# A change to a kernel

A Trainium2 kernel in raw Bass. Each change is traced through the code before it is run; then its result is given, and at the end why.

## The inputs

From the reference program:

~~~python
D_MODEL = 1024
BATCH = 1
SEQ = 512
DEPTH = 1
DEC_BATCH = 8
DEC_SEQ = 8
PAST_LEN = 4096
PAGE_SIZE = 128
N_META = 16
D_LRU = 1024
LRU_BLOCKS = 16
LRU_BW = D_LRU // LRU_BLOCKS
LRU_CONV = 4
LRU_C = 8.0
ML_HEADS = 4
D_ML = 1024
ML_DH = D_ML // ML_HEADS
MLSTM_CHUNK = 64
D_FF = 2816
FFN_CONV = 3
N_IN = D_LRU + 4 * D_ML + 2 * ML_HEADS + 2 * D_MODEL
EPS = 1e-6
kernel_name = "hawk_mlstm_parallel_gated_convffn_step"
~~~

The reference program's inputs, by name, type and shape:

~~~text
x_prompt: float32 [1, 512, 1024]
x_sample: float32 [8, 8, 1024]
state_lru_conv: float32 [1, 8, 3, 1024]
state_lru_h: float32 [1, 8, 1024]
state_mlstm_C: float32 [1, 8, 4, 256, 256]
state_mlstm_n: float32 [1, 8, 4, 256]
state_mlstm_m: float32 [1, 8, 4]
state_ffn_conv: float32 [1, 8, 2, 5632]
meta_tokens: float32 [16, 1024]
norm1_g: float32 [1, 1024]
w_in: float32 [1, 1024, 7176]
b_in: float32 [1, 7176]
lru_conv_w: float32 [1, 4, 1024]
lru_conv_b: float32 [1, 1024]
lru_w_r: float32 [1, 16, 64, 64]
lru_b_r: float32 [1, 1024]
lru_w_i: float32 [1, 16, 64, 64]
lru_b_i: float32 [1, 1024]
lru_lambda: float32 [1, 1024]
mlstm_head_g: float32 [1, 1024]
w_branch_a: float32 [1, 1024, 1024]
w_branch_b: float32 [1, 1024, 1024]
w_out: float32 [1, 1024, 1024]
norm2_g: float32 [1, 1024]
w_up: float32 [1, 1024, 5632]
ffn_conv_w: float32 [1, 3, 5632]
ffn_conv_b: float32 [1, 5632]
w_down: float32 [1, 2816, 1024]
final_g: float32 [1024]
~~~

## The kernel

This version passes the check below. Parts that the changes do not touch are left out, as marked.

~~~python
import numpy as np
import concourse.bass as bass
from concourse import mybir
from contextlib import ExitStack
F32 = mybir.dt.float32
F32R = mybir.dt.float32r
ALU = mybir.AluOpType
ACT = mybir.ActivationFunctionType
AX = mybir.AxisListType
ds = bass.ds
D = 1024
P = 128
KT = D // P
SEQ, META = 512, 16
TP = SEQ + META
NB, LS = 8, 8
T = TP + NB * LS
M0 = META - 2
HALF = M0 + 2 * P
BEGIN = 512 - HALF
HALF_D = T // 2
TD = T - META
# ... lines 23 to 48 left out
NROW = 15
# ... lines 50 to 54 left out
B_WB = B_GB + 8
B_OUT = B_WB + 8
B_FFN = B_OUT + 8
# ... lines 58 to 102 left out
def his(h, what, c=0):
    if c == 0:
        return 11 * h + ("values", "probs").index(what) + 1
    return 11 * h + 3 * c + ("state", "probs", "queries").index(what)
def lows(h, what, c=0):
    if c == 0:
        return 15 * h + ("values", "probs", "keys").index(what) + 1
    return 15 * h + 4 * c + ("state", "probs", "keys", "queries").index(what)
# ... lines 111 to 116 left out
T_WB = T_NEXT
T_OUT = T_WB + 8
T_FFN = T_OUT + 8
FC_SET = P // 18
FC = -(-UPT // FC_SET)
TB = 4 * T
# ... lines 123 to 132 left out
QK = KT // 2
QN = QK * P
QT = (TD + 2) // 2 + 1
QS = T - QT - M0
UH_F = SEQ + UP0 - QS
GROUP, LAG, GROUPS = 4, 5, 6
# ... lines 139 to 144 left out
def weight_order():
    for i in range(NPAIR):
# ... lines 147 to 152 left out
        yield "T1", i
        yield "B21", i
        yield "T2", i
        if d:
            yield "D", d[0], d[1] + 1
        yield "B22", i
# ... lines 159 to 173 left out
QUARTER = {"B11": 0, "B21": 1, "T1": 2, "B22": 3, "T3": 4}
X_FIRST = {"B11": 1, "T3": 2}
X_LATER = {"T1": 1, "B21": 2, "T2": 3, "B22": 4, "T4": 5}
def x_count(op, k):
    return 2 * k + X_FIRST[op] if op in X_FIRST else 2 * QK + 5 * k + X_LATER[op]
# ... lines 179 to 204 left out
def weight_sum_order():
    yield "T3", 0
    yield "T1", 0
    yield "T2", 0
    yield "T4", 0
    for i in range(NPAIR + 1):
# ... lines 211 to 214 left out
        if i + 1 < NPAIR:
            yield "T1", i + 1
        if i + 1 < NPAIR:
            yield "T2", i + 1
# ... lines 219 to 269 left out
def hybrid_layer(nc, a, o):
    w_in, b_in = a["w_in"][0], a["b_in"][0]
    ctx = ExitStack()
    with ctx:
        base = 16512
        def sb(name, shape, off, dt=F32):
            return nc.alloc_sbuf_tensor_at(name, shape, dt, offset=base + off)
        def sem(name):
            return ctx.enter_context(nc.semaphore(name))
        o_a = 6 * SLOT
        o_c = o_a + 16 * TB + LINE
        o_b = o_c + 8 * TB
        o_h = o_b + 8 * TB
        o_p = o_h + 85568
        SB_HEAD = 6 * TB + 10272 + 640
# ... lines 285 to 298 left out
        x_scaled = [sb(f"x_scaled{i}", [P, D], o_b + 4 * D * i if i < TT - 1 else o_h + SB_HEAD) for i in range(TT)]
        resid = sb("resid", [P, 8, T], o_b)
        x_raw = sb("x_raw", [P, 8, T], o_c)
        assert 4 * D * (TT - 1) <= 7 * TB
        x_tok = sb("x_tok", [P, TT, D], o_h)
        SB = SB_HEAD
        gate_w = sb("gate_w", [P, KT, 32], o_h + 4 * D * TT)
        gate_sel = sb("gate_sel", [P, GATE_W], o_h + 4 * D * TT + 128 * KT)
        rms_rows = sb("rms_rows", [TT, P], o_h + 4 * D * TT + 128 * KT + 256)
        assert 4 * D * TT + 128 * KT + 256 + 4 * P <= SB
        def head_slot(name, shape, off):
            return [sb(f"{name}{s}", shape, o_h + SB * s + off) for s in range(2)]
        q = head_slot("q", [P, 2, T], 0)
        k = head_slot("k", [P, 2, TW], 2 * TB)
        so = head_slot("sig_o", [P, 2, T], 2 * TB + 8 * TW)
        kt = head_slot("k_tok", [P, TT, DH], 4 * TB + 8 * TW)
        vt = head_slot("v_tok", [P, TT, VE], 4 * TB + 8 * TW + 5120)
        vl = [sb(f"v_lo{s}", [P, TT, VE], o_h + SB * s + 4 * TB + 8 * TW + 5120, F32R) for s in range(2)]
        assert 4 * TB + 8 * TW + 5120 + 4 * TT * VE <= SB
        r = o_h + 2 * SB
        rows = sb("rows", [P, NROW, P], r)
        u = sb("u", [P, 8, UW], o_h + SB)
        hh = sb("hh", [P, 8, T], o_h + SB, F32R)
        bd = [sb("lru_w_r", [P, 8, P], o_h + SB + 32 * UW), sb("lru_w_i", [P, 8, P], o_p + 512 * NROW + 1024)]
# ... lines 323 to 326 left out
        th = [sb("lru_tanh0", [P, UN], o_b + 6 * TB), sb("lru_tanh1", [P, UN], r + 40 * UN)]
        us = [sb("uc_swapped0", [P, UN], o_h + 2 * TB + 8 * TW), sb("uc_swapped1", [P, UN], o_h)]
# ... lines 329 to 333 left out
        cs = sb("c_sample", [P, 4, 2, DH], r + 2 * TB)
        cp0 = sb("c_prompt0", [P, 2, VE], r + 2 * TB + 8192)
        e1 = r + 2 * TB + 10272
        wt1 = sb("w_t1", [P, TW], e1 + TB)
        nt = sb("num_tok", [P, TT, VW], e1 + TB + 4 * TW)
        assert 2 * TB + 10272 + TB + 4 * TW + 4 * TT * VW <= 25152
# ... lines 340 to 342 left out
        assert 32320 + TB + 2 * SB <= 85568
        late = sb("c_late", [P, 2, 2, DH], o_h + 8 * TB)
        def state(h, idx):
            if idx < 4:
                return cs[:, idx]
            if idx < 6 and h + 1 == HEADS:
                return late[:, idx - 4]
            spare = hb[:, idx + 2] if idx < 6 else vf[:, idx - 6]
            return spare[:, 0:2 * DH].rearrange("p (i v) -> p i v", v=DH)
        end = [SLOT * n + 4 * (D if n < 2 else KT * WS) for n in range(6)]
        qn = sb("q_n", [P, 2, P], end[0])
        pt = sb("p_t", [P, P], end[1])
        nsq = sb("num_sq", [P, DH], end[1] + 512)
        kw = [sb(f"k_w{s}", [P, DH], end[2 + s]) for s in range(3)]
        kh = [sb(f"k_hi{s}", [P, DH], end[2 + s], F32R) for s in range(3)]
        pl = sb("p_lo", [P, P], end[1], F32R)
        ph = sb("p_hi", [P, P], o_h + 2 * SB, F32R)
        ql = sb("q_lo", [P, 2, T], o_h + 2 * SB, F32R)
        spill_at = o_c + SPILL[0] * TB
        vh = sb("v_hi", [P, 4, VE], spill_at, F32R)
        ch = sb("c_hi", [P, 2, VE], spill_at + 4128, F32R)
        cl = sb("c_lo", [P, 2, VE], spill_at + 6208, F32R)
        kl = sb("k_lo", [P, DH], spill_at + 8288, F32R)
        qh = [sb(f"q_hi{n}", [P, 2, P], spill_at + 9312 + 1024 * n, F32R) for n in range(2)]
        assert 9312 + 2048 <= (SPILL[2] - SPILL[0]) * TB
        n_rows = sb("n_rows", [72, P], end[0] + 1024)
        mask = sb("mask", [P, 2, P], end[5])
        gbs = sb("sig_gb", [P, 8, T], o_h)
# ... lines 371 to 379 stand in the diff
        rbc = sb("rstd", [P, T - M0], o_p + 512 * NROW + 1024 + 1024 + 8 * TW + 1312 - 1024)
        fout = sb("f_out", [18 * FC_SET, FC, P], o_c + 3 * TB)
        gh = [sb(f"gh{s}", [P, GROUP, TD], o_h + SB + LINE - 96 + 8 * GROUP * TD * s, F32R) for s in range(2)]
        gl = [sb(f"gl{s}", [P, GROUP, TD], o_h + SB + LINE - 96 + 8 * GROUP * TD * s + 4 * GROUP * TD, F32R) for s in range(2)]
        f_ring = 8 * QK * WS
        ring_at = [o_h + 63200 + f_ring * s if s < 4 else f_ring * (s - 4) for s in range(RING)]
        fhi = [sb(f"f_hi{s}", [P, QK * WS], ring_at[s], F32R) for s in range(RING)]
        flo = [sb(f"f_lo{s}", [P, QK * WS], ring_at[s] + 4 * QK * WS, F32R) for s in range(RING)]
        r = f_ring * (RING - 4)
        up = sb("up", [P, 2, UW_F], r)
        r += 8 * UW_F
        s_one, s_two, s_five = sb("sum_one", [P, QT], r), sb("sum_two", [P, QT], r + 1184), sb("part_five", [P, QT], r + 2 * 1184)
        r += 3 * 1184
        val_taps = sb("val_taps", [P, CV_N + 4], r)
        r += 4 * CV_N + 32
        later_sum = {op: sb(f"weight_sum_{op}", [P, QN], r + 4 * QN * n) for n, op in enumerate(("T2", "T4"))}
        r += 8 * QN + 1760
        dst = [sb(f"d_stage{s}", [P, QN], r + 4 * QN * s) for s in range(2)]
        r += 8 * QN
        x_ops = ("B11", "T3", "B21", "T1", "T2", "T4", "B22")
        x_at = [r + 4 * QK * QT * n for n in range(12)] + [o_h + 40 * QN, o_p + 512 * NROW + 1024]
# ... lines 401 to 406 stand in the diff
        gate_in_w = stage[:, 0, D + 296:D + 296 + 8 * KT].rearrange("p (k c) -> p k c", c=8)
        gate_z = sb("gate_z", [P, T], o_b + 7 * TB)
        def by_halves(ap):
            return ap.rearrange("p (h t) -> p h t", h=2)
        def gate_rows_of(ap, j):
            return bass.AP(ap.tensor, ap.offset + 32 * j, [ap.ap[0], [HEADS, 2], [1, HEADS]])
        def spaced(w):
            return w[:, 0:KT * WS].rearrange("p (k m) -> p k m", m=WS)[:, :, 0:P]
        def packed(ap):
            return ap.rearrange("p (k m) -> p k m", m=P)
        def piece(key):
            if key[0] == "D":
                return dst[DOWN_AT[key] % 2][:, 0:P * group_size(key[1])]
            if key[0] in ("T2", "T4"):
                return later_sum[key[0]][:, :] if key[1] else fst[0][:, ("T2", "T4").index(key[0])]
            return fst[key[1] % 2][:, QUARTER[key[0]]]
        def blocks_of(key):
            return group_size(key[1]) if key[0] == "D" else QK
        def in_blocks(w, key):
            kn = blocks_of(key)
            return w[:, 0:kn * WS].rearrange("p (k m) -> p k m", m=WS)[:, :, 0:P]
        FIN = META + TW
        fsq = [sb("fin_sum", [P, FIN], o_fin), sb("fin_sq0", [P, FIN], o_fin + 4 * FIN), sb("fin_sq1", [P, FIN], o_fin + 8 * FIN)]
        facc, f7 = fsq[0], sb("fin_last", [P, FIN], o_fin + 12 * FIN)
        y = sb("y", [P, TT, D], o_fin + 16 * FIN)
        y_blocks = [sb(f"y_blocks{n}", [P, TD], o_fin + 16 * FIN + 4 * D * TT + 4 * TD * n) for n in range(3)]
        assert o_fin + 16 * FIN + 4 * D * TT + 12 * TD <= o_c + 3 * TB
# ... lines 434 to 450 left out
        rinv = misc[:, 88:93]
        gbias = misc[0:HEADS, 112:114]
        mst = misc[0:HEADS, 120:128]
        mout = misc[0:HEADS, 128:137]
        gT = misc[:, 208:208 + 4 * TT]
        guard = misc[:, 228:228 + 4 * TT]
        nss, ng, rtok = misc[:, 144:149], misc[:, 152:157], misc[:, 160:165]
        wsum = misc[:, 168:170]
        ntmp = misc[:, 172:172 + 2 * NB].rearrange("p (b i) -> p b i", i=2)
        adram = nc.dram_tensor("decay_rows", [HEADS, TW], F32, kind="Internal").ap()
        xdram = nc.dram_tensor("x_turned", [P, 8 * T], F32, kind="Internal").ap()
        rdram = nc.dram_tensor("rms_rows", [TW], F32, kind="Internal").ap()
        hdram = nc.dram_tensor("head_rows", [DH, TW], F32, kind="Internal").ap()
        kdram, vdram = (nc.dram_tensor(n_, [TW, DH], F32, kind="Internal").ap() for n_ in ("key_rows", "value_rows"))
        mdram = nc.dram_tensor("merged_rows", [P, SPILL[2] - SPILL[0], T - M0], F32, kind="Internal").ap()
        ydram = nc.dram_tensor("out_rows", [TD, D], F32, kind="Internal").ap()
        edram = nc.dram_tensor("inter_rows", [HEADS, T], F32, kind="Internal").ap()
        ring = ctx.enter_context(nc.psum_tensor("ring", [P, 2, 2, 512], F32))
        bank = ctx.enter_context(nc.psum_tensor("bank", [P, 4, 512], F32))
        wide = [ring[:, s].rearrange("p h t -> p (h t)") for s in range(2)]
        def X(n):
            return bank[:, n % 2, 272:272 + P]
        def Y(n):
            return bank[:, n % 2, 0:VE]
        def NU(n):
            return bank[:, n % 2, 400:432]
        ZP = bank[:, 2:4, 0:VE]
# ... lines 478 to 483 stand in the diff
            return z[:, 512 - HALF_D + t0:512 - HALF_D + t1]
        def of_first(z, t0=0, t1=T):
            return z[:, SPLIT + t0:SPLIT + t1]
        def ring_bank(n):
            return ring[:, n % 4 // 2, n % 2]
        def turned(n):
            if n < 8:
                return ring_bank(n // 2)[:, SPLIT * (n % 2):SPLIT * (n % 2) + SPLIT]
            return ring_bank(n)[:, 0:T - SPLIT]
        def first_z(g):
            return bank2(g)[:, SPLIT - BEGIN:] if g < RAW else wide[(T_U + g) % 2]
        def halves(m0):
            return (m0, HALF), (HALF, T)
        pool_ = bank[:, :, :].rearrange("p h t -> p (h t)")
        cv = (val_taps[:, 0:CV_N], pool_[:, 0:CV_N])
        sample_product = pool_[:, CV_N:CV_N + TD - SEQ]
        acc_a = (bank[:, 2, 0:QT], bank[:, 3, 0:QT])
        acc_b, acc_c = ring[:, 0, 0, 0:QT], ring[:, 0, 1, 0:QT]
        def acc(i, op):
            return {"B21": acc_b, "T1": acc_c, "B22": acc_c}[op] if op in ("B21", "T1", "B22") else acc_a[i % 2]
        def down_out(g, m):
            if g < GROUPS - 2:
                return wide[1]
            return (wide[1], wide[0], bank2(1), wide[1], wide[0], bank2(1), wide[0], wide[1])[m]
        late_ring = wide
        def final(i):
            return bank[:, i, 0:2 * P] if i < 4 else late_ring[1][:, 0:2 * P]
# ... lines 511 to 524 left out
        rms_done, x_sq = sem("rms_done"), sem("x_sq")
# ... lines 526 to 552 left out
        xsq_done, sq_added, x2_hi, x2_lo, x2_sum = (
            sem("xsq_done"), sem("sq_added"), sem("x2_hi"), sem("x2_lo"), sem("x2_sum"))
# ... lines 555 to 575 left out
        def _(sp):
# ... lines 577 to 591 left out
            def load_tile(dst, sems, i):
# ... lines 593 to 595 left out
                elif i < TT - 1:
# ... lines 597 to 647 left out
            def main_load(g):
# ... lines 649 to 653 left out
                elif g < 24:
# ... lines 655 to 727 left out
            def spill(f0, f1):
                sp.wait_ge(tile_evicted, T_WA + f1)
                sp.dma_start(mdram[:, f0 - SPILL[0]:f1 - SPILL[0]], merged[:, f0:f1, M0:]
# ... lines 731 to 764 left out
            for h in range(HEADS):
                for n in range(2 if h else 3, 8):
                    if h and n == 3:
                        store_heads(h - 1)
                    elif h and n == 4:
# ... lines 770 to 788 left out
                if h + 1 == HEADS:
                    sp.wait_ge(x_spill, 48)
                    sp.dma_start(merged[:, SPILL[0]:SPILL[2], M0:], mdram).then_inc(x_spill, 16)
# ... lines 792 to 821 left out
                if i == 2:
                    sp.dma_start(rrow[:, :], rdram.rearrange("(o t) -> o t", o=1)[:, 0:T].to_broadcast([P, T])
                                 ).then_inc(x2_in, 16)
            sp.wait_ge(act_once, ACT_ONCE["n_ready"])
            sp.dma_start(o["p_mlstm_n"].rearrange("l b h (i p) -> (l b h i) p", p=P), n_rows[0:8, :]).then_inc(n_out, 16)
            sp.dma_start(o["s_mlstm_n"].rearrange("l b h (i p) -> (l b h i) p", p=P), n_rows[8:72, :]).then_inc(n_out, 16)
            w_up, w_down = a["w_up"][0], a["w_down"][0]
            def load_pair(i):
                if i >= 2:
                    if i == 2:
                        sp.wait_ge(piece_split, split_done("T4", 0))
                    sp.wait_ge(piece_split, split_done("T3", i - 2))
                    sp.wait_ge(t_done, WEIGHT_SUM["T4", i - 2])
                for q0, c0 in ((0, P * i), (2, FF + P * i)):
                    sp.dma_start(fst[i % 2][:, q0:q0 + 2].rearrange("p q (k m) -> p (q k) m", m=P),
                                 w_up.rearrange("(k p) m -> p k m", p=P)[:, :, c0:c0 + P]).then_inc(pair_loaded[i % 2], 16)
            def load_down(g, m):
                n = DOWN_AT["D", g, m]
                if n >= 2:
                    sp.wait_ge(piece_split, split_done(*DOWN[n - 2]))
                sp.dma_start(dst[n % 2][:, 0:P * group_size(g)].rearrange("p (k m) -> p k m", m=P),
                             w_down.rearrange("(k p) m -> p k m", p=P)[:, GROUP * g:GROUP * g + group_size(g), P * m:P * m + P]
                             ).then_inc(d_loaded[n % 2], 16)
            for f in range(8):
                if f == 4:
                    sp.wait_ge(m_done, 8)
                    load_pair(0)
# ... lines 849 to 856 stand in the diff
                if d:
                    load_down(*d)
                if i + 1 < NPAIR:
                    load_pair(i + 1)
                if d:
                    load_down(d[0], d[1] + 1)
            sp.wait_ge(n_out, 32)
            for key in DOWN[FINAL:]:
                load_down(key[1], key[2])
            def fc_store(j):
                def blocks(rows_):
                    c = rows_.rearrange("r (ft c) -> r ft c", c=P)
                    return c[:, j:UPT:FC_SET]
                n, r0 = len(range(j, UPT, FC_SET)), 18 * j
                sp.dma_start(blocks(o["p_ffn_conv"][0, 0]), fout[r0:r0 + 2, 0:n]).then_inc(f_out, 16)
                sp.dma_start(blocks(o["s_ffn_conv"][0].rearrange("b j c -> (b j) c")), fout[r0 + 2:r0 + 18, 0:n]
                             ).then_inc(f_out, 16)
            def store_feature(m):
                sp.wait_ge(y_turned, m + 1)
                for a_ in range(4):
                    d0 = P * m + 32 * a_
                    sp.dma_start(ydram.rearrange("(b t) d -> t b d", t=32)[:, :, d0:d0 + 32],
                                 y_blocks[m % 3][32 * a_:32 * a_ + 32, :].rearrange("p (b f) -> p b f", f=32)
                                 ).then_inc(y_stored[m % 3], 16)
            for m in range(4):
                store_feature(m)
            sp.wait_ge(act_once, ACT_ONCE["fc_evicted"])
# ... lines 884 to 904 left out
        def _(pool):
# ... lines 906 to 963 left out
            st(pool.memset(q[0][:, :, 0:M0], 0.0))
# ... lines 965 to 977 left out
        def _(act):
            st = Chain(act, act_step)
            def hi(b, slot, n, t, loaded):
                act.wait_ge(w_loaded[slot], loaded)
                if t is not None:
                    act.wait_ge(tile_done, t)
                act.activation(spaced(whi[:, slot]), packed(stage[:, slot, 0:n]), ACT.Copy).then_inc(w_hi, 1)
            def loads_of(b):
                return 16 * ((b + 1) // 2)
# ... lines 987 to 1011 left out
            def rms_of(i):
                n = P if i < TT - 1 else LAST
                if i in (1, 2):
                    act.wait_ge(x_sq, i)
# ... lines 1016 to 1047 left out
            hi(1, 1, D, None, 16)
# ... lines 1049 to 1051 left out
            hi(2, 0, D, None, loads_of(2))
# ... lines 1053 to 1063 left out
            act.wait_ge(w_loaded[1], loads_of(3))
# ... lines 1065 to 1074 left out
            act.activation(rms_rows[:, :], bank[0:TT, 0, 0:P], ACT.Copy).then_inc(act_once, 1)
# ... lines 1076 to 1080 left out
            def lru_sigmoids(p):
# ... lines 1082 to 1088 left out
                st(act.activation(hu(rg[:, :]), bank[:, 0:2, 0:UH], ACT.Sigmoid, bias=cols[:, C_BR + p:C_BR + p + 1]))
                act.activation(hu(ig_[p % 2][:, :]), bank[:, 2:4, 0:UH], ACT.Sigmoid, bias=cols[:, C_BI + p:C_BI + p + 1]
# ... lines 1091 to 1130 left out
            def main_hi(g):
                b = B_U + g + 2
                hi(b, b % 2, D, main_tile(g) + 1, loads_of(b))
            def project_hi(n):
                b, t = B_HEAD + n, TILES["proj", n // 8, n % 8]
                hi(b + 1, (b + 1) % 2, D, t, loads_of(b + 1))
            def project(n):
# ... lines 1138 to 1140 left out
                if h == HEADS:
# ... lines 1142 to 1144 left out
                    elif jj == 4:
                        act.wait_ge(head_done, 2 * (HEADS - 1))
                    evict(t, gbs[:, jj, M0:], of(z, M0), ACT.Sigmoid, bias=cols[:, C_BGB + jj:C_BGB + jj + 1])
# ... lines 1148 to 1159 left out
                elif part == 0:
                    evict(t, dst[:, j, M0:], of(z, M0), ACT.Identity, scale=1.0 / 16, bias=qb[:, 2 * h + j:2 * h + j + 1])
                else:
                    evict(t, dst[:, j, M0:], of(z, M0), ACT.Sigmoid, bias=bias)
# ... lines 1164 to 1172 left out
            def gate_evict():
                act.wait_ge(gate_rows_in, 48)
                act.wait_ge(pe_once, PE_ONCE["gate_summed"])
                st(act.activation(by_halves(gs[:, 0, :]), bank[0:HEADS, 2:4, 0:T // 2], ACT.Identity, bias=gbias[:, 0:1]))
                act.activation(by_halves(gs[:, 1, :]), bank[32:32 + HEADS, 2:4, 0:T // 2], ACT.Copy
# ... lines 1178 to 1180 left out
            hi(4, 0, D, T_U + 2, loads_of(4))
            act.wait_ge(rates, 1)
            act.activation(lam[0], lam[0], ACT.Exp, scale=-1.0).then_inc(act_once, 1)
            hi(5, 1, D, T_U + 1, loads_of(5))
            act.wait_ge(pe_once, PE_ONCE["gate_psum"])
            act.activation(by_halves(gate_z[:, :]), bank[:, 2:4, 0:T // 2], ACT.Copy).then_inc(act_once, 1)
            for g in range(RAW, 31):
# ... lines 1188 to 1195 left out
                elif g < 16:
# ... lines 1197 to 1199 left out
                    evict(t, merged[:, f, M0:], of(wide[t % 2], M0), ACT.Sigmoid, bias=cols[:, C_BGA + f:C_BGA + f + 1])
                elif g < 24:
                    project(g - 16)
                elif g == 24:
                    act.wait_ge(pe_once, PE_ONCE["lc_done"])
                    st(act.activation(conv_out[:, :], bank2(0)[0:27, :], ACT.Copy))
                    act.activation(h_out[:, :], bank2(1)[0:72, 0:P], ACT.Copy).then_inc(act_once, 1)
            act.wait_ge(pe_once, PE_ONCE["gt_done"])
            act.activation(guard, bank[:, 3, 0:4 * TT], ACT.Exp, scale=-1.0).then_inc(act_once, 1)
# ... lines 1209 to 1217 left out
            def hb_split(f):
                act.activation(xh[:, f, M0:], hb[:, f, M0:], ACT.Copy).then_inc(hb_hi, 1)
# ... lines 1220 to 1239 left out
            for h in range(HEADS):
                for n in range(8):
                    if n == 0:
                        prob_hi(h, 0)
                    elif n < 4:
# ... lines 1245 to 1266 left out
            hi(B_WB + 1, (B_WB + 1) % 2, D, T_WB, loads_of(B_WB + 1))
            def wb_pair(i):
                for j in range(2):
                    f = 2 * i + j
                    if not isinstance(i, int) or f:
                        hi(B_WB + f + 1, (B_WB + j + 1) % 2, D, T_WB + f, 16 * i + loads_of(B_WB + j + 1))
                    act.wait_ge(m_done, f + 1)
                    past()
                    act.activation(flat(mh[:, ds(f, 1), M0:]), flat(merged[:, ds(f, 1), M0:]), ACT.Copy).then_inc(m_hi, 1)
            wb_pair(0)
            act.wait_ge(pe_once, PE_ONCE["n_turned"])
            act.activation(n_rows[:, :], by[0:72, 0:P], ACT.Copy).then_inc(act_once, 1)
            wb_pair(1)
            with act.Fori(2, 4) as i:
                wb_pair(i)
            def piece_hi(n):
                key = PIECES[n]
                op, i = key[0], key[1]
                if op == "D":
                    d = DOWN_AT[key]
                    act.wait_ge(d_loaded[d % 2], 16 * (d // 2 + 1))
                elif op[0] == "T":
                    act.wait_ge(t_done, WEIGHT_SUM[op, i])
                else:
                    act.wait_ge(pair_loaded[i % 2], pair_in(i))
                if n >= RING:
                    act.wait_ge(tile_done, unit_done(*PIECES[n - RING]))
                act.activation(in_blocks(fhi[n % RING], key), packed(piece(key)), ACT.Copy).then_inc(piece_rounded, 1)
            def ahead(*key):
                if UNIT[key] + RING < len(PIECES):
                    piece_hi(UNIT[key] + RING)
            def gain(f):
                return cols[:, C_N2 + f:C_N2 + f + 1]
# ... lines 1300 to 1309 stand in the diff
                    x_high("B11", k_, one, f)
                    act.activation(xsum[:, k_], two, ACT.Copy, scale=gain(f))
                    act.wait_ge(x2_sum, f + 1)
                    x_high("T3", k_, xdiff[:, :], f)
                else:
                    n = QK + 3 * k_
                    act.wait_ge(x2_sum, n + 1)
                    x_high("T1", k_, xsum[:, k_])
                    x_high("B21", k_, one, f)
                    act.wait_ge(x2_sum, n + 2)
                    x_high("T2", k_, xdiff[:, :])
                if f:
                    act.wait_ge(sq_added, f)
                act.activation(xsq[:, :], resid[:, f, M0:], ACT.Square).then_inc(xsq_done, 1)
                if f >= QK:
                    act.wait_ge(x2_sum, n + 3)
                    x_high("B22", k_, xfour[:, :])
                    x_high("T4", k_, two, f)
                if f == 4:
                    piece_hi(0)
                elif f == 5:
                    piece_hi(1)
                    piece_hi(2)
                elif f == 6:
                    piece_hi(3)
                    act.activation(misc[:, 205:206], eps, ACT.Sqrt)
# ... lines 1336 to 1344 stand in the diff
                if i:
                    act.wait_ge(gate_conv if j else val_conv, i)
                act.activation(grouped(up[:, j, US0:UW_F - UG], UG)[:, :, 0:FW - 1], hist[:, :, ft:ft + UPT + 1:UPT], ACT.Copy
                               ).then_inc(hist_done, 1)
            def part_one(i):
                act.wait_ge(tile_done, unit_done("B11", i))
                if i:
                    act.wait_ge(sum_added, ADDED["C11", i - 1])
                act.activation(s_one[:, 0:QS], acc(i, "B11")[:, 0:QS], ACT.Copy).then_inc(part_copied, 1)
            def part_five(i):
                act.wait_ge(tile_done, unit_done("T1", i))
                if i:
                    act.wait_ge(sum_added, ADDED["C22", i - 1])
                act.activation(s_five[:, :], acc(i, "T1"), ACT.Copy).then_inc(part_copied, 1)
            def part_two(i):
                act.wait_ge(tile_done, unit_done("T2", i))
                if i:
                    act.wait_ge(sum_added, ADDED["C12", i - 1])
                act.activation(s_two[:, 0:QS], acc(i, "T2")[:, 0:QS], ACT.Copy).then_inc(part_copied, 1)
            def first_tap(i, j):
                ft = i + UPT // 2 * j
                act.wait_ge(up_ready, READY["C22" if j else "C21", i])
                act.wait_ge(sum_scaled, SCALED["C12" if j else "C11", i])
                act.wait_ge(hist_done, 2 * i + 2)
                if i:
                    act.wait_ge(g_lo if j else prod_done, i)
                act.activation(cv[j], up[:, j, 0:CV_N], ACT.Identity,
# ... lines 1372 to 1376 left out
            def product_hi(i):
                g, k_ = divmod(i, GROUP)
                act.wait_ge(prod_done, i + 1)
                if g >= 2:
                    act.wait_ge(tile_done, unit_done("D", g - 2, 7))
                act.activation(gh[g % 2][:, k_, 0:SEQ], cv[1][:, 0:SEQ], ACT.Copy).then_inc(g_hi, 1)
                act.activation(gh[g % 2][:, k_, SEQ:], sample_product, ACT.Copy).then_inc(g_hi, 1)
            history(0, 0)
            history(0, 1)
            for i in range(NPAIR):
# ... lines 1387 to 1399 left out
                ahead("T1", i)
                ahead("B21", i)
                ahead("T2", i)
# ... lines 1403 to 1406 left out
                ahead("B22", i)
# ... lines 1408 to 1442 left out
            st(act.activation(flat(fout[:, 0:full]), bank2(0)[0:18 * FC_SET, 0:P * full], ACT.Copy))
            st.wait()
            act.activation(fout[0:rest, full], bank2(0)[0:rest, P * full:P * full + P], ACT.Copy
# ... lines 1446 to 1466 left out
        def _(dve):
# ... lines 1468 to 1471 left out
            def square_tile(i, count):
# ... lines 1473 to 1475 left out
                if count:
                    dve.wait_ge(x_sq, count)
                stt(out=x_scaled[i][0:n, :], in0=x_tok[0:n, i], scalar=1.0, in1=x_tok[0:n, i], op0=ALU.mult,
                    op1=ALU.mult, accum_out=ss[0:n, i:i + 1]).then_inc(x_sq, 1)
# ... lines 1480 to 1483 left out
            def scale_tile(i, c0, c1):
                n = P if i < TT - 1 else LAST
                dve.wait_ge(rinv_done, i + 1)
                if i < TT - 1:
                    dve.wait_ge(x_sq, i)
# ... lines 1489 to 1655 left out
            def evict_wa(f):
# ... lines 1657 to 1659 left out
                tt(merged[:, f, M0:], of(wide[t % 2], M0), merged[:, f, M0:], ALU.mult).then_inc(tile_evicted, 1)
# ... lines 1661 to 1668 left out
            for g in range(3, 24):
# ... lines 1670 to 1682 left out
                elif g == 20:
                    gates_log_first()
                elif g == 22:
                    log1p_terms(s4, s5, LSE_TERMS - 1, LSE_MID)
                elif g == 23:
# ... lines 1688 to 1719 left out
            st(dve.memset(q[1][:, :, 0:M0], 0.0))
            st.wait()
            dve.wait_ge(lru_out, 64)
            def hb_rest(f):
                dve.wait_ge(hb_hi, f + 1)
                tt(xl[:, f, M0:], hb[:, f, M0:], xh[:, f, M0:].bitcast(F32), ALU.subtract).then_inc(hb_lo, 1)
            def turn_blocks(h, src, n):
# ... lines 1727 to 1729 left out
                elif h > 1:
# ... lines 1731 to 1733 left out
            def gated_head(h):
                dve.wait_ge(ht_in, 48 * (h + 1))
                for f in (2 * h, 2 * h + 1):
                    mul_add(hb[:, f, M0:], hb[:, f, M0:], cols[:, C_HG + f:C_HG + f + 1], so[h % 2][:, f % 2, M0:],
# ... lines 1738 to 1740 left out
            for h in range(HEADS):
# ... lines 1742 to 1777 left out
                for c in range(TT):
# ... lines 1779 to 1811 left out
                    def update_sample(idx):
                        dve.wait_ge(z_done, kap + idx + 2)
                        C, col = state(h, idx).rearrange("p i v -> p (i v)"), TP + LS * ORDER[idx] + LS - 1
                        mul_add(C, C, ebc[:, col:col + 1], bank[:, idx % 4]).then_inc(z_evicted, 1)
# ... lines 1816 to 1820 left out
                    if c < 4:
# ... lines 1822 to 1831 left out
                        elif c == 2 and h + 1 < HEADS:
                            mask_add(h + 1)
                        elif c == 3:
# ... lines 1835 to 1889 left out
                    for j in range(2):
# ... lines 1891 to 1894 left out
                        st(mul_add(hb[:, f, M0:N0], bank2(j)[:, M0:N0], gcol, so[s][:, j, M0:N0], ALU.mult, ALU.mult))
                        st.wait()
                        mul_add(grouped(hb[:, f, N0:T], PAIR), late_pairs(bank2(j)[:, N0:TW]), gcol,
# ... lines 1898 to 1904 left out
            def wb_pair(i):
                for j in range(2):
                    f, t = 2 * i + j, T_WB + 2 * i + j
                    g_, m_ = gbs[:, ds(f, 1), M0:], merged[:, ds(f, 1), M0:]
                    dve.wait_ge(tile_done, t + 1)
                    dve.wait_ge(tile_evicted, t)
                    tt(flat(g_), of(wide[(T_WB + j) % 2], M0), flat(g_), ALU.mult).then_inc(tile_evicted, 1)
# ... lines 1912 to 1914 left out
                    tt(flat(ml[:, ds(f, 1), M0:]), flat(m_), flat(mh[:, ds(f, 1), M0:]).bitcast(F32), ALU.subtract
# ... lines 1916 to 1922 left out
            def rescale(f):
                r_ = resid[:, ds(f, 1), M0:]
                tt(flat(r_), flat(r_), rrow[:, M0:], ALU.mult).then_inc(x_rescaled, 1)
# ... lines 1926 to 1930 left out
            dve.wait_ge(tile_evicted, T_OUT)
# ... lines 1932 to 1936 left out
            def weight_sum_two(i):
                w = fst[i % 2]
                dve.wait_ge(t_done, WEIGHT_SUM["T1", i])
                if i == 0:
                    dve.wait_ge(piece_split, split_done("B11", 0))
                elif i == 1:
                    dve.wait_ge(tile_done, T_OUT + 8)
                else:
                    dve.wait_ge(piece_split, split_done("T2", i - 1))
                tt(piece(("T2", i)), w[:, 2], w[:, 3], ALU.subtract).then_inc(t_done, 1)
            def weight_sum_four(i):
                dve.wait_ge(t_done, WEIGHT_SUM["T2", i])
                if i == 0:
                    dve.wait_ge(piece_split, split_done("B21", 0))
                elif i > 1:
                    dve.wait_ge(piece_split, split_done("T4", i - 1))
                tt(piece(("T4", i)), fst[i % 2][:, 1], piece(("T2", i)), ALU.add).then_inc(t_done, 1)
            def gain(f):
                return cols[:, C_N2 + f:C_N2 + f + 1]
            def halves_of(f):
                return resid[:, f, M0:M0 + QT], resid[:, f, T - QT:]
            def x_low(op, k, in_, f=None):
                dve.wait_ge(x2_hi, x_count(op, k))
                if f is None:
                    tt(fxl[op][:, k], in_, fxh[op][:, k].bitcast(F32), ALU.subtract).then_inc(x2_lo, 1)
                else:
                    mul_add(fxl[op][:, k], in_, gain(f), fxh[op][:, k].bitcast(F32), ALU.mult, ALU.subtract).then_inc(x2_lo, 1)
            st(dve.memset(rbc[:, :], 0.0))
            for f in range(8):
                t, k_ = T_OUT + f, f % QK
                one, two = halves_of(f)
                dve.wait_ge(x_rescaled, f + 1)
                dve.wait_ge(tile_done, t + 1)
                tt(resid[:, f, M0:], of(wide[t % 2], M0), resid[:, f, M0:], ALU.add).then_inc(tile_evicted, 1)
                dve.wait_ge(tile_evicted, t + 1)
                if f < QK:
                    tt(xdiff[:, :], one, two, ALU.subtract).then_inc(x2_sum, 1)
                    x_low("B11", k_, one, f)
                    x_low("T3", k_, xdiff[:, :], f)
                else:
                    n = QK + 3 * k_
                    dve.wait_ge(x2_hi, x_count("T3", k_))
                    mul_add(xsum[:, k_], two, gain(f), xsum[:, k_]).then_inc(x2_sum, 1)
                    dve.wait_ge(x2_sum, n + 1)
                    mul_add(xdiff[:, :], halves_of(k_)[0], gain(k_), xsum[:, k_], ALU.mult, ALU.subtract).then_inc(x2_sum, 1)
                    x_low("T1", k_, xsum[:, k_])
                    x_low("B21", k_, one, f)
                    dve.wait_ge(x2_sum, n + 2)
                    mul_add(xfour[:, :], one, gain(f), xdiff[:, :]).then_inc(x2_sum, 1)
                    x_low("T2", k_, xdiff[:, :])
                dve.wait_ge(xsq_done, f + 1)
                if f:
                    dve.wait_ge(sq_added, f)
                else:
                    st.wait()
                tt(rbc[:, :], rbc[:, :], xsq[:, :], ALU.add).then_inc(sq_added, 1)
                if f >= QK:
                    dve.wait_ge(x2_sum, n + 3)
                    x_low("B22", k_, xfour[:, :])
                    x_low("T4", k_, two, f)
                if f < 6:
# ... lines 1998 to 2006 stand in the diff
                st(dve.reciprocal(rbc[:, :], rbc[:, :]))
                st.wait()
            def accumulate(m):
                dve.wait_ge(fin_sq, m + 1)
                if m > 1:
                    dve.wait_ge(fin_acc, m - 1)
                tt(facc[:, META:T], facc[:, META:T], fsq[1 + m % 2][:, META:T], ALU.add).then_inc(fin_acc, 1)
            rtwo = rbc[:, QS:]
            def weight_low(*key):
                n = UNIT[key]
                dve.wait_ge(piece_rounded, rounded(*key))
                tt(in_blocks(flo[n % RING], key), packed(piece(key)), in_blocks(fhi[n % RING], key).bitcast(F32), ALU.subtract
                   ).then_inc(piece_split_dve, 1)
            def sample_rows(U):
                return grouped(U[:, US0:UW_F - UG], UG)
            def last_rows(i, j):
                st.wait()
                cpy(flast[:, i + UPT // 2 * j].rearrange("p (b l) -> p b l", l=2),
                    grouped(up[:, j, US0 - 2:UW_F - 2], UG)[:, :, 0:2]).then_inc(up_ready, 1)
            def sum_one_one(i):
                b = acc(i, "B21")[:, 0:QS]
                dve.wait_ge(part_copied, COPIED["P1", i])
                dve.wait_ge(tile_done, unit_done("B21", i))
                tt(b, s_one[:, 0:QS], b, ALU.add).then_inc(sum_added, 1)
                dve.wait_ge(sum_added, ADDED["C11", i])
                if i:
                    dve.wait_ge(val_conv, i)
                tt(up[:, 0, 0:QS], b, rbc[:, 0:QS], ALU.mult).then_inc(sum_scaled, 1)
            def sum_one_two(i):
                c = acc(i, "B22")[:, 0:QS]
                dve.wait_ge(part_copied, COPIED["P2", i])
                dve.wait_ge(tile_done, unit_done("B22", i))
# ... lines 2039 to 2043 left out
            def second_half(i, j, z):
                st(tt(up[:, j, QS:US0], z[:, 0:UH_F], rtwo[:, 0:UH_F], ALU.mult))
                ins = tt(sample_rows(up[:, j])[:, :, FW - 1:], grouped(z[:, UH_F:QT], LS), grouped(rtwo[:, UH_F:QT], LS),
# ... lines 2047 to 2075 left out
            def product_lo(i):
                g, k_ = divmod(i, GROUP)
                dve.wait_ge(g_hi, 2 * i + 1)
                st(tt(gl[g % 2][:, k_, 0:SEQ], cv[1][:, 0:SEQ], gh[g % 2][:, k_, 0:SEQ].bitcast(F32), ALU.subtract))
                st.wait()
                dve.wait_ge(g_hi, 2 * i + 2)
                tt(gl[g % 2][:, k_, SEQ:], sample_product, gh[g % 2][:, k_, SEQ:].bitcast(F32), ALU.subtract).then_inc(g_lo, 1)
            def down_evict(g, m):
                dve.wait_ge(tile_done, unit_done("D", g, m))
                tt(resid[:, m, META:], of_down(down_out(g, m), META), resid[:, m, META:], ALU.add).then_inc(tile_evicted, 1)
            for i in range(NPAIR):
                d = down_at(i)
                if i:
                    other_taps(i - 1, 1)
                    weight_sum_four(i)
# ... lines 2091 to 2096 left out
                if i + 1 < NPAIR:
                    weight_sum_two(i + 1)
# ... lines 2099 to 2132 left out
            dve.wait_ge(tile_done, unit_done("D", GROUPS - 1, 7))
# ... lines 2134 to 2154 left out
        def _(pe):
# ... lines 2156 to 2169 left out
            def gemm(b, t, bslot, tslot, kn, xh_, xl_, wait_k=None, m0=M0):
# ... lines 2171 to 2176 left out
            def keep_clock(count):
                for _ in range(count):
                    pe.transpose(bank[:, 0, 0:P], ident[:, :], ident[:, :])
# ... lines 2180 to 2190 left out
            def raw_step(g, part, kk, products=range(3)):
# ... lines 2192 to 2195 left out
                for m in products:
# ... lines 2197 to 2199 left out
                    last = pe.matmul(of_first(bank2(g), t0, t1), w[:, slot, WS * kk:WS * kk + P], x[:, f, t0:t1],
                                     start=kk == 0 and m == 0, stop=kk == KT - 1 and m == 2)
                return last
            def gate_products():
                pe.wait_ge(w_lo, 4)
                pe.wait_ge(tile_evicted, T_U + 2)
                for hf in range(2):
                    for kk in range(KT):
                        j = kk % 4
                        last = pe.matmul(bank[32 * j:32 * j + 32, 2 + hf, 0:T // 2], gate_w[:, kk, :],
# ... lines 2210 to 2212 left out
            def gate_sums():
                pe.wait_ge(gate_sel_ready, 1)
                pe.wait_ge(act_once, ACT_ONCE["gate_copied"])
                for hf in range(2):
                    last = pe.matmul(bank[0:GATE_W, 2 + hf, 0:T // 2], gate_sel[:, :],
# ... lines 2218 to 2251 left out
            pe.transpose(bank[0:TT, 0, 0:P], rms, ident[:, :]).then_inc(pe_once, 1)
# ... lines 2253 to 2276 left out
            def lru_gates(p):
# ... lines 2278 to 2284 left out
                if p == 0:
                    for g in range(2):
                        for hf in range(2):
                            last = pe.matmul(bank[:, 2 * g + hf, 0:UH], bd[g][:, p, :], uc[:, p, UH * hf:UH * hf + UH],
# ... lines 2289 to 2293 left out
                for hf in range(2):
                    c_ = slice(UH * hf, UH * hf + UH)
                    for g, k_, m_ in ((0, A, A), (0, B, B), (1, A, B), (1, B, A)):
                        x_ = us[p % 2][k_, c_] if g else uc[k_, p, c_]
                        last = pe.matmul(bank[m_, 2 * g + hf, 0:UH], bd[g][k_, p, m_], x_, start=True, stop=True,
                                         tile_position=(k_.start, m_.start), skip_group_check=True)
                last.then_inc(lru_ps, 1)
            for g in range(RAW + 1, 16):
                if g in LRU_TURN:
                    lru_gates(LRU_TURN.index(g))
                elif g == 3:
                    gate_sums()
                gemm(B_U + g, T_U + g, (B_U + g) % 2, (T_U + g) % 2, KT, xh, xl, m0=0 if g < 8 else M0)
            def fill(h, n, ks=range(KT)):
# ... lines 2308 to 2314 left out
                m0 = 0 if h < HEADS and PARTS[n // 2] in (1, 2) else M0
# ... lines 2316 to 2321 left out
            for n in range(8):
                if 16 + n in LRU_TURN:
                    lru_gates(LRU_TURN.index(16 + n))
                fill(0, n)
            for f in range(8):
                t = T_WA + f
                gemm(B_WA + f, t, (B_WA + f) % 2, t % 2, KT, hh, hl, None if f else lambda kk: pe.wait_ge(lru_lo_, kk + 1))
                if f == 0:
                    pe.wait_ge(lru_sig, 8)
                    for m in range(8):
                        pe.transpose(bank2(0)[0:27, P * m:P * m + P], ulast[:, m, :], ident[:, :])
                    pe.transpose(bank2(1)[0:72, 0:P], stage[:, 0, D + 224:D + 224 + 72], ident[:, :]).then_inc(pe_once, 1)
                elif f == 6:
                    pe.wait_ge(gates_ready, 1)
                    pe.wait_ge(act_once, ACT_ONCE["lc_ready"])
                    for b_, r0 in ((2, 32), (3, 96)):
                        for c in range(TT):
                            last = pe.transpose(bank[:, b_, 4 * c:4 * c + HEADS], gq[r0:r0 + HEADS, P * c:P * c + P],
# ... lines 2340 to 2344 left out
            for h in range(HEADS):
# ... lines 2346 to 2360 left out
                def values(c):
# ... lines 2362 to 2389 left out
                    def outer():
# ... lines 2391 to 2394 left out
                        elif h:
# ... lines 2396 to 2435 left out
                    def outers(g):
                        kappa = NKW * h + TT + g
                        pe.wait_ge(kw_done, kappa + 1)
                        for ii in range(2):
                            for j in range(4):
                                rows_ = slice(32 * j, 32 * j + 32)
                                lz = pe.matmul(bank[:, j, DH * ii:DH * ii + DH], kw[kappa % 3][rows_, P * ii:P * ii + P],
# ... lines 2443 to 2455 left out
                    def turn_back(j):
                        pe.wait_ge(nt_scaled, TT * (h + 1))
                        pe.wait_ge(z_evicted, kap + 7 + 2 * j)
                        for i in range(TT):
                            last = pe.transpose(bank2(j)[:, P * i:P * i + P], nt[:, i, P * j:P * j + P], ident[:, :])
# ... lines 2461 to 2487 left out
            for f in range(8):
                gemm(B_OUT + f, T_OUT + f, (B_OUT + f) % 2, (T_OUT + f) % 2, KT, mh, ml,
                     None if f else lambda kk: pe.wait_ge(m_lo, kk + 1))
            def up_product(op, i, first):
# ... lines 2492 to 2494 left out
                for kk in range(QK):
                    if i == 0:
                        pe.wait_ge(x2_lo, x_count(op, kk))
                    for m, (w_, x_) in enumerate(((w, fxh[op]), (w, fxl[op]), (l, fxh[op]))):
                        last = pe.matmul(z[:, 0:QT], w_[:, kk * WS:kk * WS + P], x_[:, kk], start=first and kk == 0 and m == 0,
                                         stop=kk == QK - 1 and m == 2, skip_group_check=True)
# ... lines 2501 to 2514 left out
            for i in range(NPAIR):
# ... lines 2516 to 2530 left out
                else:
                    pe.wait_ge(tile_evicted, T_OUT + 8)
                up_product("T1", i, True)
# ... lines 2534 to 2536 left out
                else:
                    pe.wait_ge(tile_evicted, T_OUT + 8)
                up_product("B21", i, True)
                if i == 0:
                    pe.wait_ge(sq_added, 8)
                    for t0, t1 in halves(M0):
                        last = pe.matmul(of(wide[1], t0, t1), ones[:, :], rbc[:, t0 - M0:t1 - M0], start=True, stop=True)
                    last.then_inc(pe_once, 1)
                pe.wait_ge(part_copied, COPIED["P1", i])
                up_product("T2", i, False)
# ... lines 2547 to 2550 left out
                up_product("B22", i, False)
# ... lines 2552 to 2565 left out
            for m in range(3, 8):
# ... lines 2567 to 2569 left out
                if m == 3:
                    pe.wait_ge(tile_evicted, down_out_count(FINAL + 3))
                    for n in range(FC):
                        ft, w_ = FC_SET * n, 18 * min(FC_SET, UPT - FC_SET * n)
                        last = pe.transpose(bank2(0)[0:w_, P * n:P * n + P],
# ... lines 2575 to 2630 left out
~~~

## The check

Each version is built for the chip and then run in the instruction-level simulator with its race detector on. The run must end, and the outputs must be finite and agree with the reference within bounds. A version can fail by a data race, a semaphore race, a deadlock, NaN or inf, wrong values, a read of memory that it has not written, or a refusal by the build. The simulator fills memory that was never written with NaN and refuses most reads of bytes that still belong to an earlier tile.

## Change 1, to the kernel above

~~~diff
--- before.py
+++ after.py
@@ -371,9 +371,6 @@
         mh = shifted("mh", o_h + SB + LINE - 96)
         ml = shifted("ml", o_h + SB + LINE - 96 + 8 * TB)
         fst = [sb(f"f_stage{s}", [P, 5, QN], o_h + 20 * QN * s) for s in range(2)]
-        xsq = sb("x_sq", [P, T - M0], o_h + 20 * QN)
-        xsum = sb("x_sum", [P, QK, QT], o_h + 20 * QN + TB)
-        xdiff = sb("x_diff", [P, QT], o_h + 20 * QN + TB + 4 * QK * QT)
         rrow = sb("rms_row", [P, T], o_h + 81632)
         flast = sb("f_last", [P, UPT, 18], o_h + 81632)
         xfour = sb("x_four", [P, QT], o_h + 81632 + TB)
@@ -401,6 +398,7 @@
         assert x_at[11] + 4 * QK * QT <= o_b
         fxh = {op: sb(f"fx_{op}", [P, QK, QT], x_at[2 * n], F32R) for n, op in enumerate(x_ops)}
         fxl = {op: sb(f"fx_{op}_lo", [P, QK, QT], x_at[2 * n + 1], F32R) for n, op in enumerate(x_ops)}
+        xsum = sb("x_sum", [P, QK, QT], x_at[2 * x_ops.index("T1") + 1])
         o_fin = r
         whi3 = sb("whi_third", [P, HK * P], o_p - 2 * SLOT - 64, F32R)
         wlo3 = sb("wlo_third", [P, HK * P], o_p - SLOT - 64, F32R)
@@ -478,6 +476,7 @@
         by = bank[:, 2]
         def bank2(s):
             return bank[:, 2 * s:2 * s + 2].rearrange("p h t -> p (h t)")
+        xsq, xdiff = bank2(0)[:, 0:T - M0], bank[:, 3, 0:QT]
         def of(z, t0=0, t1=T):
             return z[:, BEGIN + t0:BEGIN + t1]
         def of_down(z, t0, t1=T):
@@ -849,8 +848,6 @@
                 b = B_OUT + f
                 sp.wait_ge(w_lo, b - 1)
                 load(b, b % 2, a["w_out"][0], slice(P * f, P * f + P))
-            sp.wait_ge(sq_added, 8)
-            sp.wait_ge(x2_lo, x_count("B22", QK - 1))
             load_pair(1)
             for i in range(1, NPAIR):
                 d = down_at(i + 1)
@@ -1300,10 +1297,11 @@
             def x_high(op, k, in_, f=None):
                 act.activation(fxh[op][:, k], in_, ACT.Copy, scale=1.0 if f is None else gain(f)).then_inc(x2_hi, 1)
             act.wait_ge(m_lo, 8)
+            hi(B_OUT + 1, (B_OUT + 1) % 2, D, T_OUT, loads_of(B_OUT + 1))
             for f in range(8):
                 b, t, k_ = B_OUT + f, T_OUT + f, f % QK
-                if f < 7:
-                    hi(b + 1, (b + 1) % 2, D, t, loads_of(b + 1))
+                if f < 6:
+                    hi(b + 2, b % 2, D, t + 1, loads_of(b + 2))
                 act.wait_ge(tile_evicted, t + 1)
                 one, two = resid[:, f, M0:M0 + QT], resid[:, f, T - QT:]
                 if f < QK:
@@ -1336,9 +1334,9 @@
                     act.wait_ge(w_lo, B_FFN)
                     piece_hi(4)
                     piece_hi(5)
+            piece_hi(6)
             act.wait_ge(pe_once, PE_ONCE["ssum_done"])
             act.activation(rbc[:, :], of(wide[1], M0), ACT.Sqrt, scale=1.0 / D, bias=eps).then_inc(act_once, 1)
-            piece_hi(6)
             hist = cols[:, C_FC:C_FC + P * NB].rearrange("p (b c) -> p b c", c=P)
             def history(i, j):
                 ft = i + UPT // 2 * j
@@ -1998,9 +1996,10 @@
                     rescale(f + 2)
                 if f == 4:
                     weight_sums(0)
+                elif f == 5:
+                    weight_sum_two(0)
                 elif f == 6:
-                    weight_sum_two(0)
-            weight_sum_four(0)
+                    weight_sum_four(0)
             def inverse_rms():
                 dve.wait_ge(sq_added, 8)
                 dve.wait_ge(act_once, ACT_ONCE["frms"])
~~~

### Trace

1. The hunks, in order.
- H1: removes the SBUF tensors `xsq`, `xsum`, `xdiff`, which lay over `fst[1]` at `o_h + 20 * QN`.
- H2: `xsum` becomes an F32 alias of `x_at[2 * x_ops.index("T1") + 1]` = `x_at[7]`, the bytes of `fxl["T1"]`.
- H3: `xsq` = `bank2(0)[:, 0:T - M0]`, `xdiff` = `bank[:, 3, 0:QT]`, both in PSUM.
- H4: SP drops the waits on `sq_added` 8 and `x2_lo` before `load_pair(1)`, which writes `fst[1]`.
- H5: ACT issues `hi` one block earlier; touches `whi`, `stage`, `w_hi`, `tile_done`, `w_loaded`.
- H6: `piece_hi(6)` moves ahead of the `ssum_done` wait.
- H7: DVE moves `weight_sum_two(0)` to f = 5 and `weight_sum_four(0)` to f = 6; touches `fst[0][:, 0]`, `fst[0][:, 1]`, `t_done`, `piece_split`.

2. Numbers. T = 592, M0 = 14, T − M0 = 578, TD = 576, QK = 4, QN = 512, QT = 290. `xsq` covers all of `bank[:, 0]` and 66 columns of `bank[:, 1]`; `xdiff` sits in `bank[:, 3]`. `x_count`: B11 = 2k+1, T3 = 2k+2, T1 = 9+5k, B21 = 10+5k, T2 = 11+5k, B22 = 12+5k, T4 = 13+5k.

3. H3, operands. The Trainium skill, page "PSUM — Partial Sum Buffer", lets ScalarE and VectorE write 4-byte dtypes, allows one PSUM tensor input per VectorE instruction, and makes two engines in one bank and quadrant at once a collision, reads included. `x_low("T3")`, `x_low("T2")` and `mul_add(xfour, one, gain(f), xdiff)` each read one PSUM input. So does `tt(rbc, rbc, xsq)`. All are fp32, so the operands are legal.

4. Do ACT and DVE meet in `bank[:, 3]`?
- f < 4: DVE writes `xdiff` (`x2_sum` f+1). ACT reads after `wait_ge(x2_sum, f + 1)`. DVE's `x_low("T3")` waits for `x2_hi` 2k+2, which is that ACT read. The next write follows `wait_ge(tile_evicted, t + 1)` on an instruction issued after `x_low`.
- f = 4 (n = 4): DVE writes `xdiff` (`x2_sum` 6). ACT reads it in `x_high("T2")` after `wait_ge(x2_sum, n + 2)`, raising `x2_hi` to 11. DVE reads it in `mul_add(xfour...)` after only `x_low("B21")` (`x2_hi` 10) and `x2_sum` 6.
- Nothing orders those two reads. In SBUF this was harmless; now both read `bank[:, 3]` on all quadrants. ACT issues T2 directly behind B21, while DVE runs `x_low("B21")` and then `mul_add(xfour...)`, so overlap is possible. The same holds for f = 5, 6, 7 (`x2_hi` 16, 21, 26 not awaited). A bank conflict by the cited rule.

5. `xsq`. ACT writes after `sq_added` f; DVE reads after `xsq_done` f+1. The accesses alternate cleanly. PE writes `acc_a` = (`bank[:, 2]`, `bank[:, 3]`). Pair 0 uses `bank[:, 2]`, disjoint from both new tensors. Pair 1 uses `bank[:, 3]`, but follows `up_product("B22", 0)`, which waits `x2_lo` 27, and the last `x_low("T2")` is count 26. Earlier use: `turn_back` writes `bank2(j)` and DVE reads it before the merge, which precedes `tile_done` for T_OUT. ACT's `n_rows` read of `bank[:, 2]` lies in neither tensor.

6. H2, `xsum` over `fxl["T1"]`. For f < 4 ACT writes `xsum[:, k_]`. At f = 4 DVE updates it (`x2_sum` 5), then `mul_add(xdiff, ..., xsum[:, k_])` reads it (`x2_sum` 6). `x_low("T1")` then writes `fxl["T1"][:, k_]`, the same bytes, in place.
- ACT's read `x_high("T1")` is covered by `wait_ge(x2_hi, 9)`.
- DVE's own preceding read is not covered by a wait: `wait_ge(x2_sum, n + 2)` comes two instructions later, and `x2_hi` 9 depends only on `x2_sum` 5.
- The Trainium skill, page "VectorE: DVE Perf Modes", measures stale data for read-after-write; on write-after-read within VectorE it does not say. The `st.wait()` in the printed `product_lo` stands between two instructions with disjoint operands, so it settles nothing. This remains a possible race at f = 4, issued ahead of step 4's conflict.
- Values: nothing reads `xsum[:, k_]` after `x_low("T1")`; PE reads `fxl` after `x2_lo`. What used `x_at[7]` earlier is unchanged in kind, but ACT now first writes it at f = 0 instead of DVE at f = 4. The `act.wait_ge(m_lo, 8)` and `tile_evicted` T_OUT+1 precede it; the earlier owners are left out.

7. H4. `load_pair(1)` has no wait of its own (`if i >= 2`). It now issues after `sp.wait_ge(w_lo, B_OUT + 6)`. `fst[1]` spans `o_h` + 10240 to 20480, inside `gbs` (8·TB = 18944 bytes) and `late` (from 18944). `gbs` readers finish by `m_done` 8, which SP awaits at f == 4. `late` belongs to the last head, finished before the merge; SP's stores of it are left out. The three tensors that the dropped waits protected no longer live there. `weight_sum_two(1)` writes `later_sum`, elsewhere. Closed by `sp.wait_ge(m_done, 8)`.

8. H5. Old calls: blocks B_OUT+1..+7 with wait `tile_done` T_OUT+f. New calls: block +1 (wait T_OUT) before the loop, then block f+2 in slot `b % 2` with wait t+1, for f = 0..5. That gives the same seven blocks, slots and thresholds: block B_OUT+2 waits T_OUT+1, block B_OUT+7 waits T_OUT+6. Deadlock? `hi(b + 2)` needs tile f done and load b+2. SP issues that load after `w_lo` b+1, which follows `hi(b)`, already issued. SP's `m_done` 8 does not depend on this loop. The producer of `w_lo` is left out; no cycle shows in the printed lines.

9. H7. At DVE f = 5, `weight_sum_two(0)` waits `split_done("B11", 0)`. By `weight_order`, B11 comes early; ACT issues `piece_hi(0)` at the end of f = 4 and `piece_hi(1)`, `piece_hi(2)` at the end of f = 5. ACT's f = 5 needs `x2_sum` n+3 and `sq_added` 5, which DVE raises before this point. At f = 6, `weight_sum_four(0)` needs B21's split, which follows T1; `piece_hi(3)` comes in ACT's f = 6 and needs nothing later from DVE. The order of `t_done` (T3, T1, T2, T4) is kept. The piece indices and the split's producer are left out.

10. H6. `piece_hi(6)` needs `t_done` or `pair_loaded`, plus `unit_done(PIECES[6 - RING])` if RING ≤ 6. For RING = 6 that is piece 0, which PE finishes before the sum matmul and independently of the Sqrt. RING is left out; no cycle is visible.

11. Weighing. The build has nothing illegal in the printed operands, and values agree if orders hold. Two unordered pairs remain, both first at f = 4: DVE's write-after-read on `xsum`/`fxl["T1"]`, which may count as queue-ordered, and the ACT/DVE reads of `xdiff` in `bank[:, 3]`, which no semaphore separates on four trips and which the bank rule forbids. The second ranks first, since it rests on a stated rule. The forecast is a data race, with a pass possible if two reads go unreported.

Verdict before the run: it fails with a data race (chance of passing: 40 in 100).

### Result

The version failed with a data race.

~~~text
PsumBankConflict: PSUM bank conflict (core 0): DVE READ(bank) and the earlier Activation READ(bank) both use PSUM bank 7, partitions 0-31, and nothing orders them: the earlier instruction is Activation instruction #409 and engine DVE is only synchronized with Activation instructions through #408.
Prior Instruction I-2535 : ACT Activation wait:S[x2_sum]>=6 out=[dt.float32r@fx_T2_166_set:[[1160, 128], [1, 290]]] in=[dt.float32@bank_set+1536:[[2048, 128], [1, 290]], 0, 1, 0] func=ActivationFunctionType.Copy  update:S[x2_hi]++1
Current Instruction I-5197 : DVE TensorScalarPtr wait:S[x2_sum]>=6 out=[dt.float32@x_four_132_set:[[290, 128], [1, 290]]] in=[dt.float32@resid_61_set+2382:[[4736, 128], [1, 290]], dt.float32@cols_188_set+12:[[1920, 128], [1, 1]], dt.float32@bank_set+1536:[[2048, 128], [1, 290]]] op0=AluOpType.mult reverse0=False op1=AluOpType.add reverse1=False apply_transpose=False is_tensor_scalar_addr=False is_scalar_tensor_tensor=True is_tensor_tensor_scan=False negate_second_output=False  update:S[x2_sum]++1
~~~

## Trying a fix

Step 4 found this pair. Bank 7 is `bank[:, 3]`, at `bank_set+1536`; both instructions wait only `x2_sum` >= 6, at f = 4. `mul_add(xfour...)` needs ACT #409, the T2 read, finished: `x2_hi` at `x_count("T2", k_)`, awaited in the loop for all four trips.

~~~diff
--- before.py
+++ after.py
@@ -1981,4 +1981,5 @@
                     x_low("B21", k_, one, f)
                     dve.wait_ge(x2_sum, n + 2)
+                    dve.wait_ge(x2_hi, x_count("T2", k_))
                     mul_add(xfour[:, :], one, gain(f), xdiff[:, :]).then_inc(x2_sum, 1)
                     x_low("T2", k_, xdiff[:, :])
~~~

The wait puts `x_high("T2")` before DVE's read in `mul_add(xfour...)` on every trip f = 4 to 7. ACT needs only `x2_sum` n + 2 for that read, already raised, so no cycle arises, and no count changes. The risks are faults hidden so far: the moved weight sums, the early `load_pair(1)`, or a left-out PE write into the banks of `xsq` and `xdiff`. The printed orders cover these, so a pass is likely. Chance of passing: 84 in 100.

The patched version passed the check.

The run confirms that the added wait cures the conflict; the patched version was not run on a chip. It gives up the overlap of ACT's T2 read with `mul_add(xfour...)`, and leaves the wait inside `x_low("T2")` redundant. "The printed orders cover these" is too strong: parts of `weight_order`, the split's producer and other PE lines are left out. No run tested the moved weight sums or `load_pair(1)` alone.

## Why change 1 failed

The deciding rule comes from the Trainium skill, page "PSUM — Partial Sum Buffer": two engines may not touch one bank and quadrant at once, reads included. Before the change the same lines read SBUF, where these two unordered reads do no harm.

A chip would be harmed when the reads overlap (not run): that page reports `PSUM_COLLISION` and wrong data for ScalarE-read against VectorE-read.

The trace in hindsight. The verdict before the run was right, and step 4 decided it.

Step 6's write-after-read on `xsum`/`fxl["T1"]` stands unchanged in the patched version, so the checker accepts it; that settles nothing about the chip. The patched version's run also ended, which settles for this check the deadlock doubts of steps 8 to 10; these had rested on left-out lines.

To carry over. When a scratch tensor moves from SBUF into PSUM, list every read and write of that bank, those of other tensors in it included. Check that any two of them by different engines that touch the same quadrant are ordered, directly or through a chain of waits, reads against reads included.
